# A change to a kernel

A Trainium2 kernel in Tile. Each change is traced through the code before it is run; then its result is given, and at the end why.

## The inputs

From the reference program:

~~~python
D_MODEL = 1024
BATCH = 1
SEQ = 1024
DEPTH = 1
CHUNK = 64
MIX_WIDTH = D_MODEL
CONV_WIDTH = MIX_WIDTH // 2
RET_WIDTH = MIX_WIDTH - CONV_WIDTH
RET_HEADS = 4
RET_HEAD_DIM = RET_WIDTH // RET_HEADS
CONV_KERNEL = 31
D_FF = 4 * D_MODEL
ROPE_BASE = 10000.0
EPS = 1e-6
IN_WIDTH = 2 * CONV_WIDTH + 4 * RET_WIDTH
kernel_name = "hybrid_conv_retention_encoder"
_first_inputs = setup_inputs
_narrow_inputs = setup_inputs
_drawn_inputs = setup_inputs
def setup_inputs(seed: int = 0) -> dict:
    key = jax.random.key(seed)
    ks = jax.random.split(key, 16)
    f32 = jnp.float32
    nrm = lambda k, shape, scale: jax.random.normal(k, shape, f32) * scale
    return {
        "x": nrm(ks[0], (BATCH, SEQ, D_MODEL), 1.0),
        "norm1_g": 1.0 + nrm(ks[1], (DEPTH, D_MODEL), 0.02),
        "w_in": nrm(ks[2], (DEPTH, D_MODEL, IN_WIDTH), D_MODEL ** -0.5),
        "conv_w": nrm(ks[3], (DEPTH, CONV_KERNEL, CONV_WIDTH), CONV_KERNEL ** -0.5),
        "conv_b": nrm(ks[4], (DEPTH, CONV_WIDTH), 0.02),
        "conv_ln_g": 1.0 + nrm(ks[5], (DEPTH, CONV_WIDTH), 0.02),
        "conv_ln_b": nrm(ks[6], (DEPTH, CONV_WIDTH), 0.02),
        "ret_norm_g": 1.0 + nrm(ks[7], (DEPTH, RET_WIDTH), 0.02),
        "w_out": nrm(ks[8], (DEPTH, MIX_WIDTH, D_MODEL), MIX_WIDTH ** -0.5),
        "norm2_g": 1.0 + nrm(ks[9], (DEPTH, D_MODEL), 0.02),
        "w_ff1": nrm(ks[10], (DEPTH, D_MODEL, D_FF), D_MODEL ** -0.5),
        "w_ff2": nrm(ks[11], (DEPTH, D_FF, D_MODEL), D_FF ** -0.5),
        "final_g": 1.0 + nrm(ks[12], (D_MODEL,), 0.02),
    }
def setup_inputs(seed=0):
    import zlib
    import numpy as np
    out = dict(_first_inputs(seed))
    spreads = {}
    factors = {'norm1_g': 2.859,
     'conv_b': 15.958,
     'conv_ln_g': 46.488,
     'conv_ln_b': 52.475,
     'ret_norm_g': 20.415,
     'norm2_g': 10.484,
     'final_g': 8.263}
    for name, (base, spread) in spreads.items():
        noise = np.random.default_rng([zlib.crc32(name.encode()), seed]).standard_normal(out[name].shape)
        drawn = base * np.exp(spread * noise) if base else spread * noise
        out[name] = __import__('jax').numpy.asarray(drawn.astype(out[name].dtype))
    for name, factor in factors.items():
        out[name] = (out[name] * factor).astype(out[name].dtype)
    return out
def setup_inputs(seed=0):
    out = dict(_narrow_inputs(seed))
    wider = {'conv_ln_g': 4.18, 'conv_ln_b': 3.82, 'ret_norm_g': 3.73, 'final_g': 3.23}
    for name, times in wider.items():
        mean = out[name].mean()
        out[name] = (mean + times * (out[name] - mean)).astype(out[name].dtype)
    return out
def setup_inputs(seed=0):
    import zlib
    import numpy as np
    out = dict(_drawn_inputs(seed))
    spreads = {}
    factors = {}
    for name, (base, spread) in spreads.items():
        noise = np.random.default_rng([zlib.crc32(name.encode()), seed]).standard_normal(out[name].shape)
        drawn = base * np.exp(spread * noise) if base else spread * noise
        out[name] = __import__('jax').numpy.asarray(drawn.astype(out[name].dtype))
    for name, factor in factors.items():
        out[name] = (out[name] * factor).astype(out[name].dtype)
    return out
~~~

## The kernel

This version passes the check below.

~~~python
from contextlib import ExitStack, contextmanager
import concourse.bass as bass
import concourse.tile as tile
from concourse import mybir
from concourse.masks import make_identity
from concourse._compat import with_exitstack
F32 = mybir.dt.float32
F32R = mybir.dt.float32r
BF16 = mybir.dt.bfloat16
AF = mybir.ActivationFunctionType
ALU = mybir.AluOpType
PSUM = bass.MemoryType.PSUM
P = 128
D = 1024
S = 1024
CW = 512
H = 4
KT = 31
PAD = KT - 1
CHUNK = 64
FF = 4096
EPS = 1e-6
ND = D // P
NB = S // P
NC = CW // P
NF = FF // P
HALF = 512
GB = 2
NG = NB // GB
WARM = 11
QUOTA = (4, 16, 11, 11, 13, 33, 22, 14)
@with_exitstack
def hybrid_layer_kernel(
    ctx: ExitStack,
    tc: tile.TileContext,
    x: bass.AP,
    x_cols: bass.AP,
    w_in: bass.AP,
    w_out: bass.AP,
    w1: bass.AP,
    w2: bass.AP,
    vecs: bass.AP,
    final_g: bass.AP,
    trig: bass.AP,
    decay: bass.AP,
    out: bass.AP,
):
    nc = tc.nc
    pool = lambda name, bufs, **kw: ctx.enter_context(tc.tile_pool(name=name, bufs=bufs, **kw))
    const = pool("const", 1)
    blkp = pool("blkp", NB)
    wp = pool("wp", 13)
    rawp = pool("rawp", 2)
    cp = pool("cp", 7)
    sp = pool("sp", 11)
    tiny = pool("tiny", 8)
    ps = pool("ps", 4, space=PSUM)
    pr = pool("pr", 4, space=PSUM)
    @contextmanager
    def background():
        kept = tc.cur_priority
        tc.cur_priority = kept + 1_000_000
        yield
        tc.cur_priority = kept
    ones = const.tile([P, P], F32, name="ones")
    nc.vector.memset(ones, 1.0)
    ident = const.tile([P, P], F32, name="ident")
    make_identity(nc, ident)
    mhalf = const.tile([P, H], F32, name="mhalf")
    nc.gpsimd.memset(mhalf, -0.5)
    eps1 = const.tile([P, 1], F32, name="eps1")
    nc.gpsimd.memset(eps1, EPS)
    minus1 = const.tile([P, 1], F32, name="minus1")
    nc.gpsimd.memset(minus1, -1.0)
    NV = vecs.shape[1]
    vec = const.tile([P, NV], F32, name="vec")
    o = 0
    cols = {}
    for nm, n in (("n1", ND), ("n2", ND), ("lg", NC), ("lb", NC), ("rg", NC), ("cb", NC), ("cw", NC * KT)):
        cols[nm] = o
        o += n
    col = lambda nm, i: vec[:, cols[nm] + i : cols[nm] + i + 1]
    trg = const.tile([P, 2, NB, 64], F32, name="trg")
    dec = const.tile([P, H * P + 2 * NB * H], F32, name="dec")
    mask = dec[:, 0 : H * P].rearrange("p (h t) -> p h t", h=H)
    vdec = dec[:, H * P : H * P + NB * H].rearrange("p (b h) -> p b h", b=NB)
    oeps = dec[:, H * P + NB * H :].rearrange("p (b h) -> p b h", b=NB)
    ordered = {mybir.EngineType.PE, mybir.EngineType.Activation, mybir.EngineType.DVE}
    def load_raw(src, spare=False):
        if spare:
            raw = cp.tile(list(src.shape), F32, tag="c", name="raw")
        else:
            raw = rawp.tile(list(src.shape), F32, tag="raw", name="raw")
        nc.sync.dma_start(raw, src)
        return raw
    def split_row(raw, w, i):
        nc.scalar.activation(w[:, 0, i], raw[:, i], AF.Copy)
        nc.vector.tensor_tensor(w[:, 1, i], raw[:, i], w[:, 0, i].bitcast(F32), ALU.subtract)
    def split(raw, scales):
        w = wp.tile([P, 2] + list(raw.shape[1:]), F32R, tag="w", name="w")
        for i in range(raw.shape[1]) if scales else [slice(None)]:
            if scales is None:
                split_row(raw, w, i)
            else:
                nc.scalar.activation(w[:, 0, i], raw[:, i], AF.Copy, scale=scales[i])
                nc.vector.scalar_tensor_tensor(
                    w[:, 1, i], raw[:, i], scales[i], w[:, 0, i].bitcast(F32), ALU.mult, ALU.subtract
                )
        return w
    def load_split(src, scales):
        return split(load_raw(src), scales)
    pe_log, tap_log = [], []
    def mm3(acc, lh, ll, rh, rl, first, last):
        nc.tensor.matmul(acc, lhsT=lh, rhs=rh, start=first, stop=False)
        nc.tensor.matmul(acc, lhsT=lh, rhs=rl, start=False, stop=False)
        pe_log.append(nc.tensor.matmul(acc, lhsT=ll, rhs=rh, start=False, stop=last))
    def rstd_of(var, scale, n=1):
        m = tiny.tile([P, H], F32, tag="m", name="m")
        nc.gpsimd.tensor_scalar(m[:, :n], var, scale, EPS, ALU.mult, ALU.add)
        r = tiny.tile([P, H], F32, tag="r", name="r")
        nc.gpsimd.tensor_tensor(r[:, :n], m[:, :n], mhalf[:, :n], ALU.pow)
        return r
    def mean_sq(src):
        tr = sp.tile([P, D], BF16, tag="s", name="trash")
        ss = tiny.tile([P, 1], F32, tag="ss1", name="ss")
        nc.scalar.activation(tr, src, AF.Square, scale=D**-0.5, accum_out=ss)
        return ss
    class Columns:
        def __init__(self):
            self.tiles = {}
        def new(self, h):
            for g in range(2):
                for k in range(2):
                    self.tiles[h, g, k] = wp.tile([P, 4, HALF], F32R, tag="w", name="cols")
        def quad(self, g, k, t):
            return self.tiles[t // 4, g, k][:, :, (t % 4) * P : (t % 4 + 1) * P]
        def block(self, d, k, t):
            return self.quad(d // 4, k, t)[:, d % 4]
        def half(self, d, k, h):
            return self.tiles[h, d // 4, k][:, d % 4]
    def columns_of(src, dst, t):
        if t % 4 == 0:
            dst.new(t // 4)
        for g in range(2):
            pt = pr.tile([P, 4, P], F32, tag="r", name="pt")
            for i in range(4):
                d = 4 * g + i
                nc.tensor.transpose(out=pt[:, i], in_=src[:, d * P : (d + 1) * P], identity=ident)
            split_evac(pt, dst.quad(g, 0, t), dst.quad(g, 1, t))
    def split_evac(src, hi, lo):
        nc.scalar.activation(hi, src, AF.Copy)
        nc.vector.tensor_tensor(lo, src, hi.bitcast(F32), ALU.subtract)
    blk = [blkp.tile([P, 2, CW], F32, tag="blk", name=f"blk{b}") for b in range(NB)]
    flat = lambda b: blk[b].rearrange("p n e -> p (n e)")
    hT = Columns()
    def chunk_w(c):
        return [load_split(w_in[c, i], None) for i in range(ND // 2)]
    def proj_tokens(w, b, acc, d, first, last):
        lh = hT.block(d, 0, b)
        ll = hT.block(d, 1, b)
        mm3(acc, lh, ll, w[d // 2][:, 0, d % 2], w[d // 2][:, 1, d % 2], first, last)
    def bank(i):
        if i % 2:
            return pr.tile([P, HALF], F32, tag="r", name="acc")
        return ps.tile([P, HALF], F32, tag="mm", name="acc")
    def proj_group(w, blocks, i=0):
        accs = [bank(i) for _ in blocks]
        for d in range(ND):
            for a, b in zip(accs, blocks):
                proj_tokens(w, b, a, d, d == 0, d == ND - 1)
        return accs
    r1 = {}
    def evac_v(b, acc):
        nc.vector.scalar_tensor_tensor(
            blk[b][:, 0].rearrange("p (h e) -> p h e", h=H),
            acc.rearrange("p (h e) -> p h e", h=H),
            r1[b],
            vdec[:, b].unsqueeze(2).broadcast_to([P, H, P]),
            ALU.mult,
            ALU.mult,
        )
    def split_cols(raw, dp, h):
        for i in range(2):
            split_col(raw, dp, h, i)
    def split_col(raw, dp, h, i):
        d = 2 * dp + i
        hi, lo = hT.half(d, 0, h), hT.half(d, 1, h)
        nc.scalar.activation(hi, raw[:, i], AF.Copy, scale=col("n1", d))
        nc.vector.scalar_tensor_tensor(lo, raw[:, i], col("n1", d), hi.bitcast(F32), ALU.mult, ALU.subtract)
    def stats(t):
        xt = cp.tile([P, D], F32, tag="c", name="xt")
        nc.sync.dma_start(xt, x[t * P : (t + 1) * P, :])
        r1[t] = const.tile([P, 1], F32, name=f"r1_{t}")
        m = tiny.tile([P, 1], F32, tag="nmr", name="m1")
        nc.gpsimd.tensor_tensor(m, mean_sq(xt), eps1, ALU.add)
        nc.gpsimd.tensor_tensor(r1[t], m, mhalf[:, 0:1], ALU.pow)
    def glu_accs(j):
        return [[bank(j) for _ in range(2)] for _ in range(2)]
    def glu_proj(w, j, accs, d, h):
        for q in range(2):
            lo = (2 * j + q) * P
            mm3(
                accs[q][h],
                w[d // 2][:, 0, d % 2, lo : lo + P],
                w[d // 2][:, 1, d % 2, lo : lo + P],
                hT.half(d, 0, h),
                hT.half(d, 1, h),
                d == 0,
                d == ND - 1,
            )
    glu, marks = [], []
    def glu_gate(accs):
        g = cp.tile([P, PAD + S], F32, tag="c", name="glu")
        nc.gpsimd.memset(g[:, 0:PAD], 0.0)
        for h in range(2):
            zg = sp.tile([P, HALF], F32, tag="s", name="zg")
            nc.vector.tensor_tensor(zg, accs[1][h], r1_row[h], ALU.mult)
            sg = sp.tile([P, HALF], F32, tag="s", name="sg")
            nc.scalar.activation(sg, zg, AF.Sigmoid)
            sr = sp.tile([P, HALF], F32, tag="s", name="sr")
            nc.gpsimd.tensor_tensor(sr, sg, r1_row[h], ALU.mult)
            nc.vector.tensor_tensor(g[:, PAD + h * HALF : PAD + (h + 1) * HALF], accs[0][h], sr, ALU.mult)
        glu.append(g)
        marks.append(len(pe_log))
    for h in range(2):
        hT.new(h)
    xc = [[cp.tile([P, 2, HALF], F32, tag="c", name="xcol") for _ in range(2)] for _ in range(ND // 2)]
    nc.sync.dma_start(vec, vecs)
    raws = [rawp.tile([P, 2, CW], F32, tag="raw", name="raw") for _ in range(ND // 2)]
    for i in range(2):
        nc.sync.dma_start(xc[0][0][:, i], x_cols[0, 0][:, i])
        nc.sync.dma_start(raws[0][:, i], w_in[1, 0][:, i])
    nc.sync.dma_start(xc[0][1], x_cols[0, 1])
    for i in range(1, ND // 2):
        nc.sync.dma_start(xc[i][0], x_cols[i, 0])
        nc.sync.dma_start(raws[i], w_in[1, i])
        nc.sync.dma_start(xc[i][1], x_cols[i, 1])
    w = []
    accs = glu_accs(0)
    with tc.manual_schedule(engines=ordered):
        idle = pr.tile([P, 4, P], F32, tag="r", name="idle")
        for i in range(WARM):
            nc.tensor.matmul(idle[:, i % 4], lhsT=ones, rhs=ones, start=True, stop=True)
        warm = tiny.tile([P, 1], F32, tag="ss1", name="warm")
        nc.scalar.activation(warm, mhalf[:, 0:1], AF.Square)
        for i in range(ND // 2):
            w.append(wp.tile([P, 2, 2, CW], F32R, tag="w", name="w"))
            for k in range(2):
                split_col(xc[i][0], i, 0, k)
                split_row(raws[i], w[i], k)
            split_cols(xc[i][1], i, 1)
            for h in range(2):
                for d in (2 * i, 2 * i + 1):
                    glu_proj(w, 0, accs, d, h)
    nc.sync.dma_start(dec, decay)
    for t in range(NB):
        stats(t)
    first, accs = accs, [[bank(1)], [bank(1)]]
    for d in range(ND):
        glu_proj(w, 1, accs, d, 0)
    r1_row = []
    for h in range(2):
        pb = pr.tile([P, 4, P], F32, tag="r", name="pb")
        for i in range(4):
            diag = sp.tile([P, P], F32, tag="s", name="diag")
            nc.gpsimd.tensor_scalar(diag, ident, r1[4 * h + i], None, ALU.mult)
            nc.tensor.matmul(pb[:, i], lhsT=ones, rhs=diag, start=True, stop=True)
        row = sp.tile([P, HALF], F32, tag="s", name="row")
        nc.scalar.activation(row, pb.rearrange("p i t -> p (i t)"), AF.Copy)
        r1_row.append(row)
    nc.sync.dma_start(trg, trig)
    glu_gate(first)
    wv = chunk_w(0)
    for q in range(2):
        accs[q].append(bank(1))
    for d in range(ND):
        glu_proj(w, 1, accs, d, 1)
    glu_gate(accs)
    def glu_tile(w, j):
        accs = glu_accs(j)
        for d in range(ND):
            for h in range(2):
                glu_proj(w, j, accs, d, h)
        return accs
    for g in range(NG):
        if g == NG - 1:
            w = chunk_w(2)
        pair = range(GB * g, GB * g + GB)
        for t, acc in zip(pair, proj_group(wv, pair, g)):
            evac_v(t, acc)
    marks.append(len(pe_log))
    for j in range(2):
        if j == 1:
            wk = chunk_w(3)
        glu_gate(glu_tile(w, j))
    ys = []
    with background():
        for c in range(NC):
            y = cp.tile([P, S], F32, tag="c", name="y")
            tap = lambda k: col("cw", c * KT + k)
            nc.scalar.activation(y, glu[c][:, 0:S], AF.Identity, bias=col("cb", c), scale=tap(0))
            for k in range(1, KT):
                tap_log.append(
                    nc.vector.scalar_tensor_tensor(y, glu[c][:, k : k + S], tap(k), y, ALU.mult, ALU.add)
                )
            ys.append(y)
    def rotary(b, acc, dst):
        a4 = acc.rearrange("p (h k f) -> p h k f", h=H, k=2)
        t1 = sp.tile([P, CW], F32, tag="s", name="t1")
        t2 = sp.tile([P, H, 2, 64], F32, tag="s", name="t2")
        cos = trg[:, 0, b].unsqueeze(1).broadcast_to([P, 2 * H, 64])
        sin = trg[:, 1, b].unsqueeze(1).broadcast_to([P, H, 64])
        nc.vector.scalar_tensor_tensor(
            t1.rearrange("p (k f) -> p k f", f=64), acc.rearrange("p (k f) -> p k f", f=64), r1[b], cos, ALU.mult, ALU.mult
        )
        for k in range(2):
            nc.vector.scalar_tensor_tensor(t2[:, :, k], a4[:, :, 1 - k], r1[b], sin, ALU.mult, ALU.mult)
        t14 = t1.rearrange("p (h k f) -> p h k f", h=H, k=2)
        d4 = dst.rearrange("p (h k f) -> p h k f", h=H, k=2)
        nc.vector.tensor_tensor(d4[:, :, 0], t14[:, :, 0], t2[:, :, 0], ALU.subtract)
        nc.vector.tensor_tensor(d4[:, :, 1], t14[:, :, 1], t2[:, :, 1], ALU.add)
    w = wk
    for g in range(2):
        if g == 1:
            wq = chunk_w(4)
        for b, acc in zip(range(4 * g, 4 * g + 4), proj_group(w, range(4 * g, 4 * g + 4), g)):
            rotary(b, acc, blk[b][:, 1])
    marks.append(len(pe_log))
    state = [None]
    pstate = pr.tile([P, H, P], F32, tag="r", name="pstate")
    def rotated(b, acc):
        qr = sp.tile([P, CW], F32, tag="s", name="qr")
        rotary(b, acc, qr)
        return qr
    def retention(b, qr):
        v = blk[b][:, 0].rearrange("p (h e) -> p h e", h=H)
        k = blk[b][:, 1].rearrange("p (h e) -> p h e", h=H)
        pk = pr.tile([P, H, P], F32, tag="r", name="pk")
        for h in range(H):
            nc.tensor.transpose(out=pk[:, h], in_=k[:, h], identity=ident)
        kT = sp.tile([P, H, P], F32, tag="s", name="kT")
        nc.scalar.activation(kT, pk, AF.Copy)
        pq = pr.tile([P, H, P], F32, tag="r", name="pq")
        for h in range(H):
            nc.tensor.transpose(out=pq[:, h], in_=qr[:, h * P : (h + 1) * P], identity=ident)
        qT = sp.tile([P, H, P], F32, tag="s", name="qT")
        nc.scalar.activation(qT, pq, AF.Copy)
        old = state[0]
        if b < NB - 1:
            for h in range(H):
                nc.tensor.matmul(
                    pstate[:, h], lhsT=k[:, h], rhs=v[:, h],
                    start=b == 0 and h == 0, stop=b == NB - 2, skip_group_check=True,
                )
            state[0] = sp.tile([P, H, P], F32, tag="s", name="state")
            nc.scalar.activation(state[0], pstate, AF.Copy)
        yield
        psc = pr.tile([P, H, P], F32, tag="r", name="psc")
        for h in range(H):
            nc.tensor.matmul(psc[:, h], lhsT=kT[:, h], rhs=qT[:, h], start=True, stop=True)
        sT = sp.tile([P, H, P], F32, tag="s", name="sT")
        nc.vector.tensor_tensor(sT, psc, mask, ALU.mult)
        yield
        po = pr.tile([P, H, P], F32, tag="r", name="po")
        for h in range(H):
            nc.tensor.matmul(po[:, h], lhsT=sT[:, h], rhs=v[:, h], start=True, stop=old is None)
            if old is not None:
                nc.tensor.matmul(po[:, h], lhsT=qT[:, h], rhs=old[:, h], start=False, stop=True)
        ss = tiny.tile([P, H], F32, tag="ss", name="sso")
        tr = sp.tile([P, H, P], BF16, tag="s", name="trash")
        for h in range(H):
            nc.scalar.activation(tr[:, h], po[:, h], AF.Square, scale=P**-0.5, accum_out=ss[:, h : h + 1])
        m = tiny.tile([P, H], F32, tag="m", name="mo")
        nc.gpsimd.tensor_tensor(m, ss, oeps[:, b], ALU.add)
        r = tiny.tile([P, H], F32, tag="r", name="ro")
        nc.gpsimd.tensor_tensor(r, m, mhalf, ALU.pow)
        for h in range(H):
            nc.scalar.activation(v[:, h], po[:, h], AF.Copy, scale=r[:, h : h + 1])
        yield
    def retain(waiting):
        runs = [retention(b, qr) for b, qr in waiting]
        for _ in range(3):
            for run in runs:
                next(run)
    waiting = []
    for g in range(NG):
        if g == NG - 1:
            wg = chunk_w(5)
        blocks = range(GB * g, GB * g + GB)
        accs = proj_group(wq, blocks)
        retain(waiting)
        waiting = [(b, rotated(b, acc)) for b, acc in zip(blocks, accs)]
    marks.append(len(pe_log))
    def load_wo(first, scales):
        return [
            load_split(w_out[first + c].unsqueeze(1), [col("rg", c)] if scales else None) for c in range(NC)
        ]
    def out_proj(wo, mh, ml):
        accs = []
        for n in range(2):
            acc = ps.tile([P, HALF], F32, tag="mm", name="acc")
            for c in range(NC):
                mm3(
                    acc, mh[:, c], ml[:, c],
                    wo[c][:, 0, 0, n * HALF : (n + 1) * HALF],
                    wo[c][:, 1, 0, n * HALF : (n + 1) * HALF],
                    c == 0, c == NC - 1,
                )
            accs.append(acc)
        return accs
    def split_tiles(src):
        mh = sp.tile([P, NC, P], F32R, tag="s", name="mh")
        ml = sp.tile([P, NC, P], F32R, tag="s", name="ml")
        split_evac(src, mh, ml)
        return mh, ml
    def ret_side(b):
        xr = [sp.tile([P, HALF], F32, tag="s", name="xr") for _ in range(2)]
        for n in range(2):
            nc.sync.dma_start(xr[n], x[b * P : (b + 1) * P, n * HALF : (n + 1) * HALF])
        pt = pr.tile([P, NC, P], F32, tag="r", name="pt")
        for c in range(NC):
            nc.tensor.transpose(out=pt[:, c], in_=blk[b][:, 0, c * P : (c + 1) * P], identity=ident)
        return split_tiles(pt), xr
    rsides = {}
    for g in range(NG):
        if g == NG - 1:
            wo = load_wo(NC, True)
        blocks = range(GB * g, GB * g + GB)
        accs = proj_group(wg, blocks)
        retain(waiting)
        waiting = []
        for b, acc in zip(blocks, accs):
            sg = sp.tile([P, CW], F32, tag="s", name="sg")
            nc.scalar.activation(sg, acc, AF.Silu, scale=r1[b])
            nc.vector.tensor_tensor(blk[b][:, 0], blk[b][:, 0], sg, ALU.mult)
            if b in (4, 5):
                rsides[b - 4] = ret_side(b - 4)
    normed, sides = {}, {}
    def conv_norm(b):
        py = pr.tile([P, NC, P], F32, tag="r", name="py")
        for c in range(NC):
            nc.tensor.transpose(out=py[:, c], in_=ys[c][:, b * P : (b + 1) * P], identity=ident)
        st = tiny.tile([P, 6], F32, tag="st", name="st")
        nc.vector.bn_stats(st, py.rearrange("p c e -> p (c e)"))
        mv = tiny.tile([P, 2], F32, tag="mv", name="mv")
        nc.vector.bn_aggr(mv, st)
        r = rstd_of(mv[:, 1:2], 1.0)
        yn = sp.tile([P, CW], F32, tag="s", name="yn")
        nmr = tiny.tile([P, 1], F32, tag="nmr", name="nmr")
        nc.gpsimd.tensor_scalar(nmr, mv[:, 0:1], r[:, 0:1], -1.0, ALU.mult, ALU.mult)
        nc.scalar.activation(
            yn, py.rearrange("p c e -> p (c e)"), AF.Identity, bias=nmr[:, 0:1], scale=r[:, 0:1]
        )
        normed[b] = yn
    def conv_side(b):
        yn = normed.pop(b)
        pt = pr.tile([P, NC, P], F32, tag="r", name="pt")
        for c in range(NC):
            nc.tensor.transpose(out=pt[:, c], in_=yn[:, c * P : (c + 1) * P], identity=ident)
        a = sp.tile([P, NC, P], F32, tag="s", name="a")
        for c in range(NC):
            nc.scalar.activation(a[:, c], pt[:, c], AF.Silu, bias=col("lb", c), scale=col("lg", c))
        sides[b] = split_tiles(a)
    marks.append(len(pe_log))
    for b in range(NB):
        if b + 2 < NB:
            rsides[b + 2] = ret_side(b + 2)
        if b == NB - 2:
            woa = load_wo(0, False)
        if b >= NB - 3:
            conv_norm(b - (NB - 3))
        if b >= NB - 2:
            conv_side(b - (NB - 2))
        (mh, ml), xr = rsides.pop(b)
        for n, acc in enumerate(out_proj(wo, mh, ml)):
            nc.vector.tensor_tensor(blk[b][:, n], acc, xr[n], ALU.add)
    marks.append(len(pe_log))
    i = 0
    for (a, b), n in zip(zip(marks, marks[1:]), QUOTA):
        for j in range(n):
            if i < len(tap_log):
                pe = pe_log[min(a + (b - a) * j // n, len(pe_log) - 1)]
                tc.add_manual_dep(
                    tap_log[i].ins if hasattr(tap_log[i], "ins") else tap_log[i],
                    (pe.ins if hasattr(pe, "ins") else pe).name,
                    mybir.DependencyInfo(mybir.DependencyClass.NoSync, mybir.DependencyReason.DATA),
                    reason="VectorE's time goes to the matmuls first",
                )
            i += 1
    h2T = Columns()
    r2 = {}
    for b in range(NB):
        if b + 3 < NB:
            conv_norm(b + 3)
        if b + 2 < NB:
            conv_side(b + 2)
        if b >= 1:
            columns_of(flat(b - 1), h2T, b - 1)
        for n, acc in enumerate(out_proj(woa, *sides.pop(b))):
            nc.vector.tensor_tensor(blk[b][:, n], acc, blk[b][:, n], ALU.add)
        r2[b] = const.tile([P, 1], F32, name=f"r2_{b}")
        m = tiny.tile([P, 1], F32, tag="nmr", name="m2")
        nc.gpsimd.tensor_tensor(m, mean_sq(flat(b)), eps1, ALU.add)
        nc.gpsimd.tensor_tensor(r2[b], m, minus1, ALU.pow)
    hid = {}
    def load_split1(f):
        return split(load_raw(w1[f]), [col("n2", d) for d in range(ND)])
    def ff1_half(f, w, h):
        acc = pr.tile([P, HALF], F32, tag="r", name="acc1")
        for d in range(ND):
            mm3(
                acc, w[:, 0, d], w[:, 1, d],
                h2T.half(d, 0, h),
                h2T.half(d, 1, h),
                d == 0, d == ND - 1,
            )
        rl = sp.tile([P, HALF], F32, tag="s", name="rl")
        nc.scalar.activation(rl, acc, AF.Relu)
        sq = sp.tile([P, HALF], F32, tag="s", name="sq")
        nc.vector.scalar_tensor_tensor(sq, acc, 0.0, rl, ALU.max, ALU.mult)
        hi, lo = hid[f]
        sl = slice(h * HALF, (h + 1) * HALF)
        split_evac(sq, hi[:, sl], lo[:, sl])
    def new_hid(f):
        hid[f] = (
            cp.tile([P, S], F32R, tag="c", name="hid_h"),
            cp.tile([P, S], F32R, tag="c", name="hid_l"),
        )
    def ff1(f):
        w = load_split1(f)
        new_hid(f)
        for h in range(2):
            ff1_half(f, w, h)
    fg = [sp.tile([P, HALF], F32, tag="s", name="fg") for _ in range(2)]
    for n in range(2):
        nc.sync.dma_start(fg[n], final_g[n * HALF : (n + 1) * HALF].partition_broadcast(P))
    def ff2_piece(w, fs, b, lo, hi):
        acc = ps.tile([P, hi - lo], F32, tag="mm", name="acc2")
        for i, f in enumerate(fs):
            h, l = hid[f]
            mm3(
                acc, h[:, b * P : (b + 1) * P], l[:, b * P : (b + 1) * P],
                w[i][:, 0, 0, lo:hi],
                w[i][:, 1, 0, lo:hi],
                i == 0, i == len(fs) - 1,
            )
        xb = flat(b)[:, lo:hi]
        nc.vector.scalar_tensor_tensor(xb, acc, r2[b], xb, ALU.mult, ALU.add)
        return xb
    def w2_of(fs):
        return [load_split(w2[f].unsqueeze(1), None) for f in fs]
    def ff2(fs):
        w = w2_of(fs)
        for b in range(NB):
            for n in range(2):
                ff2_piece(w, fs, b, n * HALF, (n + 1) * HALF)
    def store(b, r, gained=None, halves=(1, 0)):
        for n in halves:
            ot = sp.tile([P, HALF], F32, tag="s", name="ot")
            if gained is None:
                nc.vector.scalar_tensor_tensor(ot, blk[b][:, n], r, fg[n], ALU.mult, ALU.mult)
            elif n:
                nc.vector.tensor_scalar(ot, gained[n], r, None, ALU.mult)
            else:
                nc.scalar.activation(ot, gained[n], AF.Copy, scale=r)
            nc.sync.dma_start(out[b * P : (b + 1) * P, n * HALF : (n + 1) * HALF], ot)
    def ff2_last(fs):
        w = w2_of(fs)
        rs = []
        for b in range(NB):
            last = b == NB - 1
            cuts = [0, HALF, D - HALF // 2, D] if last else [0, HALF, D]
            var = eps1
            for i, (lo, hi) in enumerate(zip(cuts, cuts[1:])):
                xb = ff2_piece(w, fs, b, lo, hi)
                tr = sp.tile([P, HALF], BF16, tag="s", name="trash")
                ss = tiny.tile([P, 1], F32, tag="ss1", name="ss")
                nc.scalar.activation(tr[:, : hi - lo], xb, AF.Square, scale=D**-0.5, accum_out=ss)
                more = tiny.tile([P, 1], F32, tag="nmr", name="var")
                nc.gpsimd.tensor_tensor(more, var, ss, ALU.add)
                var = more
                if i == 0 and b > 0:
                    store(b - 1, rs[b - 1], halves=(1,) if last else (1, 0))
                if last and i == 0:
                    gained = [sp.tile([P, HALF], F32, tag="s", name="gained") for _ in range(2)]
                    nc.gpsimd.tensor_tensor(gained[0], xb, fg[0], ALU.mult)
            r = tiny.tile([P, 1], F32, tag="r1", name="r")
            nc.gpsimd.tensor_tensor(r, var, mhalf[:, 0:1], ALU.pow)
            rs.append(r)
        store(NB - 2, rs[NB - 2], halves=(0,))
        nc.vector.tensor_tensor(gained[1], blk[NB - 1][:, 1], fg[1], ALU.mult)
        store(NB - 1, r, gained)
    ws = [load_split1(f) for f in range(2)]
    for f in range(2):
        new_hid(f)
    for h in range(2):
        for f in range(2):
            ff1_half(f, ws[f], h)
            if h == 0:
                if f == 0:
                    columns_of(flat(NB - 1), h2T, NB - 1)
    cuts = [0] + list(range(3, NF - 3, 2)) + [NF - 3, NF]
    groups = [list(range(a, b)) for a, b in zip(cuts, cuts[1:])]
    for f in groups[0][2:]:
        ff1(f)
    for i, fs in enumerate(groups[:-1]):
        nxt = groups[i + 1]
        if i > 0:
            ff1(nxt[0])
        ff2(fs)
        for f in nxt[i > 0 :]:
            ff1(f)
    ff2_last(groups[-1])
def _constants():
    import numpy as np
    e = -np.arange(0, P, 2, dtype=np.float64) / P
    inv = (10000.0**e).astype(np.float32)
    ang = (np.arange(S, dtype=np.float32)[:, None] * inv[None, :]).astype(np.float32).astype(np.float64)
    trig = np.stack([np.cos(ang), np.sin(ang)]).astype(np.float32)
    trig = trig.reshape(2, NB, P, 64).transpose(2, 0, 1, 3)
    lg = np.log(1.0 - 2.0 ** (-5.0 - np.arange(H)))
    i = np.arange(P, dtype=np.float64)
    s, t = i[:, None], i[None, :]
    d = np.where(s // CHUNK == t // CHUNK, np.abs(t - s), t - s)
    seen = (s // CHUNK) <= (t // CHUNK)
    dec = np.zeros((P, H * P + 2 * NB * H))
    for h in range(H):
        dec[:, h * P : (h + 1) * P] = np.where(seen, np.exp(lg[h] * (d - (t - s))), 0.0)
        for b in range(NB):
            dec[:, H * P + b * H + h] = np.exp(lg[h] * (P - 1 - i - P * b))
            dec[:, H * P + (NB + b) * H + h] = EPS * P * np.exp(-2.0 * lg[h] * (P * (b - 1) + i + 1))
    return np.ascontiguousarray(trig), dec.astype(np.float32)
def kernel(x, norm1_g, w_in, conv_w, conv_b, conv_ln_g, conv_ln_b, ret_norm_g, w_out, norm2_g, w_ff1, w_ff2, final_g):
    import numpy as np
    import concourse.bacc as bacc
    from concourse.bass_utils import run_bass_kernel_spmd as run
    pcol = lambda v: np.asarray(v).reshape(-1, P).T
    wi = np.asarray(w_in)[0]
    q0 = 2 * CW
    chunks = [wi[:, q0 + 2 * CW : q0 + 3 * CW]]
    for c in range(2):
        for_a = [wi[:, (2 * c + j) * P : (2 * c + j + 1) * P] for j in range(2)]
        for_g = [wi[:, CW + (2 * c + j) * P : CW + (2 * c + j + 1) * P] for j in range(2)]
        chunks.append(np.concatenate([for_a[0], for_g[0], for_a[1], for_g[1]], axis=1))
    chunks += [wi[:, q0 + CW : q0 + 2 * CW], wi[:, q0 : q0 + CW], wi[:, q0 + 3 * CW : q0 + 4 * CW]]
    trig, decay = _constants()
    cw = np.asarray(conv_w)[0].T.reshape(NC, P, KT).transpose(1, 0, 2).reshape(P, NC * KT)
    arrays = {
        "x": np.asarray(x)[0],
        "x_cols": np.asarray(x)[0].reshape(2, HALF, ND // 2, 2, P).transpose(2, 0, 4, 3, 1),
        "w_in": np.stack(chunks).reshape(6, ND // 2, 2, P, CW).transpose(0, 1, 3, 2, 4),
        "w_out": np.asarray(w_out)[0].reshape(2 * NC, P, D),
        "w1": np.asarray(w_ff1)[0].reshape(ND, P, NF, P).transpose(2, 1, 0, 3),
        "w2": np.asarray(w_ff2)[0].reshape(NF, P, D),
        "vecs": np.concatenate(
            [pcol(norm1_g), pcol(norm2_g), pcol(conv_ln_g), pcol(conv_ln_b), pcol(ret_norm_g), pcol(conv_b), cw], axis=1
        ),
        "final_g": np.asarray(final_g),
        "trig": trig,
        "decay": decay,
    }
    nc = bacc.Bacc("TRN2", target_bir_lowering=False, num_devices=1)
    ins, args = {}, []
    for name, a in arrays.items():
        a = np.ascontiguousarray(a)
        ins[f"in_{name}_dram"] = a
        args.append(nc.dram_tensor(f"in_{name}_dram", a.shape, mybir.dt.from_np(a.dtype), kind="ExternalInput").ap())
    args.append(nc.dram_tensor("out_0_dram", (S, D), F32, kind="ExternalOutput").ap())
    with tile.TileContext(nc) as tc:
        hybrid_layer_kernel(tc, *args)
    r = run(nc, [ins], core_ids=[0])
    return r.results[0]["out_0_dram"].reshape(1, S, D)
~~~

## The check

Each version is built for the chip and then run in the instruction-level simulator with its race detector on. The run must end, and the outputs must be finite and agree with the reference within bounds. A version can fail by a data race, a semaphore race, a deadlock, NaN or inf, wrong values, a read of memory that it has not written, or a refusal by the build. The simulator fills memory that was never written with NaN and refuses most reads of bytes that still belong to an earlier tile. Tile gives a tile its slot at its first write; tiles of one tag take their slots in the order in which the code first writes them, while other ready work may be reordered; a deadlock over slots is found when the kernel is built.

## Change 1, to the kernel above

~~~diff
--- before.py
+++ after.py
@@ -29,6 +29,7 @@
 NG = NB // GB
 WARM = 11
 QUOTA = (4, 16, 11, 11, 13, 33, 22, 14)
+NPAIR = NF // 2
 @with_exitstack
 def hybrid_layer_kernel(
     ctx: ExitStack,
@@ -54,6 +55,9 @@
     cp = pool("cp", 7)
     sp = pool("sp", 11)
     tiny = pool("tiny", 8)
+    xd = pool("xd", 1, space=bass.MemoryType.DRAM)
+    tabs_scope = tc.tile_pool(name="tabs", bufs=1)
+    tabs = tabs_scope.__enter__()
     ps = pool("ps", 4, space=PSUM)
     pr = pool("pr", 4, space=PSUM)
     @contextmanager
@@ -70,8 +74,6 @@
     nc.gpsimd.memset(mhalf, -0.5)
     eps1 = const.tile([P, 1], F32, name="eps1")
     nc.gpsimd.memset(eps1, EPS)
-    minus1 = const.tile([P, 1], F32, name="minus1")
-    nc.gpsimd.memset(minus1, -1.0)
     NV = vecs.shape[1]
     vec = const.tile([P, NV], F32, name="vec")
     o = 0
@@ -80,8 +82,8 @@
         cols[nm] = o
         o += n
     col = lambda nm, i: vec[:, cols[nm] + i : cols[nm] + i + 1]
-    trg = const.tile([P, 2, NB, 64], F32, name="trg")
-    dec = const.tile([P, H * P + 2 * NB * H], F32, name="dec")
+    trg = tabs.tile([P, 2, NB, 64], F32, name="trg")
+    dec = tabs.tile([P, H * P + 2 * NB * H], F32, name="dec")
     mask = dec[:, 0 : H * P].rearrange("p (h t) -> p h t", h=H)
     vdec = dec[:, H * P : H * P + NB * H].rearrange("p (b h) -> p b h", b=NB)
     oeps = dec[:, H * P + NB * H :].rearrange("p (b h) -> p b h", b=NB)
@@ -110,10 +112,11 @@
     def load_split(src, scales):
         return split(load_raw(src), scales)
     pe_log, tap_log = [], []
-    def mm3(acc, lh, ll, rh, rl, first, last):
-        nc.tensor.matmul(acc, lhsT=lh, rhs=rh, start=first, stop=False)
-        nc.tensor.matmul(acc, lhsT=lh, rhs=rl, start=False, stop=False)
-        pe_log.append(nc.tensor.matmul(acc, lhsT=ll, rhs=rh, start=False, stop=last))
+    def mm3(acc, lh, ll, rh, rl, first, last, loose=False):
+        kw = dict(skip_group_check=True) if loose else {}
+        nc.tensor.matmul(acc, lhsT=lh, rhs=rh, start=first, stop=False, **kw)
+        nc.tensor.matmul(acc, lhsT=lh, rhs=rl, start=False, stop=False, **kw)
+        pe_log.append(nc.tensor.matmul(acc, lhsT=ll, rhs=rh, start=False, stop=last, **kw))
     def rstd_of(var, scale, n=1):
         m = tiny.tile([P, H], F32, tag="m", name="m")
         nc.gpsimd.tensor_scalar(m[:, :n], var, scale, EPS, ALU.mult, ALU.add)
@@ -487,73 +490,277 @@
                     reason="VectorE's time goes to the matmuls first",
                 )
             i += 1
-    h2T = Columns()
-    r2 = {}
+    h2, stash = {}, {}
+    for j in range(2):
+        for k in range(2):
+            stash[k, j] = xd.tile([P, 4, HALF], F32, name=f"stash{k}{j}")
+    n2row = cp.tile([P, D], F32, tag="c", name="n2row")
+    for g in range(2):
+        pb = pr.tile([P, 4, P], F32, tag="r", name="pb")
+        for i in range(4):
+            diag = sp.tile([P, P], F32, tag="s", name="diag")
+            nc.gpsimd.tensor_scalar(diag, ident, col("n2", 4 * g + i), None, ALU.mult)
+            nc.tensor.matmul(pb[:, i], lhsT=ones, rhs=diag, start=True, stop=True)
+        nc.scalar.activation(n2row[:, g * HALF : (g + 1) * HALF], pb.rearrange("p i t -> p (i t)"), AF.Copy)
+    def normed_columns(b, r):
+        xn = cp.tile([P, D], F32, tag="c", name="xn")
+        nc.vector.scalar_tensor_tensor(xn, flat(b), r, n2row, ALU.mult, ALU.mult)
+        j, t = divmod(b, 4)
+        cols = slice(t * P, (t + 1) * P)
+        for k in range(2):
+            if t == 0:
+                h2[k, j] = [wp.tile([P, 4, HALF], F32R, tag="w", name="h2") for _ in range(2)]
+            pt = pr.tile([P, 4, P], F32, tag="r", name="pt")
+            for i in range(4):
+                d = 4 * k + i
+                nc.tensor.transpose(out=pt[:, i], in_=xn[:, d * P : (d + 1) * P], identity=ident)
+            split_evac(pt, h2[k, j][0][:, :, cols], h2[k, j][1][:, :, cols])
+            full = sp.tile([P, 4, P], F32, tag="s", name="full")
+            nc.scalar.activation(full, pt, AF.Copy)
+            nc.sync.dma_start(stash[k, j][:, :, cols], full)
+    rn = {}
     for b in range(NB):
         if b + 3 < NB:
             conv_norm(b + 3)
         if b + 2 < NB:
             conv_side(b + 2)
         if b >= 1:
-            columns_of(flat(b - 1), h2T, b - 1)
+            normed_columns(b - 1, rn.pop(b - 1))
         for n, acc in enumerate(out_proj(woa, *sides.pop(b))):
             nc.vector.tensor_tensor(blk[b][:, n], acc, blk[b][:, n], ALU.add)
-        r2[b] = const.tile([P, 1], F32, name=f"r2_{b}")
         m = tiny.tile([P, 1], F32, tag="nmr", name="m2")
         nc.gpsimd.tensor_tensor(m, mean_sq(flat(b)), eps1, ALU.add)
-        nc.gpsimd.tensor_tensor(r2[b], m, minus1, ALU.pow)
-    hid = {}
-    def load_split1(f):
-        return split(load_raw(w1[f]), [col("n2", d) for d in range(ND)])
-    def ff1_half(f, w, h):
-        acc = pr.tile([P, HALF], F32, tag="r", name="acc1")
-        for d in range(ND):
-            mm3(
-                acc, w[:, 0, d], w[:, 1, d],
-                h2T.half(d, 0, h),
-                h2T.half(d, 1, h),
-                d == 0, d == ND - 1,
-            )
+        rn[b] = tiny.tile([P, 1], F32, tag="r1", name="rn")
+        nc.gpsimd.tensor_tensor(rn[b], m, mhalf[:, 0:1], ALU.pow)
+    tabs_scope.__exit__(None, None, None)
+    hx = pool("hx", 1)
+    NAMES = ("M1", "M2", "M6", "M5", "M7", "M3", "M4")
+    def sums_of(new, a11, a12, a21, a22):
+        s = [new(i) for i in range(4)]
+        nc.vector.tensor_tensor(s[0], a21, a22, ALU.add)
+        nc.vector.tensor_tensor(s[1], s[0], a11, ALU.subtract)
+        nc.vector.tensor_tensor(s[2], a11, a21, ALU.subtract)
+        nc.vector.tensor_tensor(s[3], a12, s[1], ALU.subtract)
+        return s
+    def load_pair(p):
+        raw = []
+        for i in range(2):
+            r = rawp.tile([P, ND, P], F32, tag="raw", name="raw")
+            nc.sync.dma_start(r, w1[2 * p + i])
+            raw.append(r)
+        return raw
+    def split_pairs(raw):
+        hi = cp.tile(list(raw.shape), F32R, tag="c", name="w1h")
+        lo = cp.tile(list(raw.shape), F32R, tag="c", name="w1l")
+        split_evac(raw, hi, lo)
+        return hi, lo
+    def prep_pair(p):
+        raw = [r.rearrange("p (k d) f -> p k d f", k=2) for r in load_pair(p)]
+        ops = {}
+        hi, lo = split_pairs(raw[0])
+        for k, nm in enumerate(("M1", "M2")):
+            ops[nm] = hi[:, k], lo[:, k]
+        t12 = cp.tile([P, 2, 4, P], F32, tag="c", name="t12")
+        t34 = cp.tile([P, 2, 4, P], F32, tag="c", name="t34")
+        sums_of(lambda i: (t12 if i < 2 else t34)[:, i % 2], raw[0][:, 0], raw[0][:, 1], raw[1][:, 0], raw[1][:, 1])
+        a22 = [sp.tile([P, 4, P], F32R, tag="s", name="a22") for _ in range(2)]
+        split_evac(raw[1][:, 1], *a22)
+        ops["M4"] = a22
+        for t, names in ((t12, ("M5", "M6")), (t34, ("M7", "M3"))):
+            hi, lo = split_pairs(t)
+            for k, nm in enumerate(names):
+                ops[nm] = hi[:, k], lo[:, k]
+        return ops
+    xs = {}
+    def keep(p, name, t):
+        nc.sync.dma_start(xs[p][name], t)
+    def square(src, rl=None):
+        t = sp.tile([P, HALF], F32, tag="s", name="hid")
+        if rl is None:
+            rl = src
+        nc.vector.scalar_tensor_tensor(t, src, 0.0, rl, ALU.max, ALU.mult)
+        return t
+    def relu(acc):
         rl = sp.tile([P, HALF], F32, tag="s", name="rl")
         nc.scalar.activation(rl, acc, AF.Relu)
-        sq = sp.tile([P, HALF], F32, tag="s", name="sq")
-        nc.vector.scalar_tensor_tensor(sq, acc, 0.0, rl, ALU.max, ALU.mult)
-        hi, lo = hid[f]
-        sl = slice(h * HALF, (h + 1) * HALF)
-        split_evac(sq, hi[:, sl], lo[:, sl])
-    def new_hid(f):
-        hid[f] = (
-            cp.tile([P, S], F32R, tag="c", name="hid_h"),
-            cp.tile([P, S], F32R, tag="c", name="hid_l"),
-        )
-    def ff1(f):
-        w = load_split1(f)
-        new_hid(f)
-        for h in range(2):
-            ff1_half(f, w, h)
+        return rl
+    def keep_operands(p, c11, c12, c21, c22):
+        s = sums_of(lambda i: sp.tile([P, HALF], F32, tag="s", name="xsum"), c11, c21, c12, c22)
+        for name, t in zip(("M1", "M2", "M6", "M5", "M7", "M3", "M4"), (c11, c21, s[1], s[0], s[2], s[3], c22)):
+            keep(p, name, t)
+    def new_operands(p):
+        u, s = divmod(p, 2)
+        if p == NPAIR - 1:
+            return
+        if s == 0:
+            n = 1 if p == NPAIR - 2 else 2
+            for name in NAMES:
+                xs[u, name] = xd.tile([P, n, HALF], F32, name=f"x{u}{name}")
+        xs[p] = {name: xs[u, name][:, s] for name in NAMES}
+    def plain_pair(p):
+        w = [split_pairs(r) for r in load_pair(p)]
+        yield
+        c = {}
+        for i in range(2):
+            for j in range(2):
+                acc = bank(i + j)
+                for d in range(ND):
+                    k, e = divmod(d, 4)
+                    mm3(acc, w[i][0][:, d], w[i][1][:, d], h2[k, j][0][:, e], h2[k, j][1][:, e], d == 0, d == ND - 1)
+                c[i, j] = square(acc, relu(acc))
+        keep_operands(p, c[0, 0], c[0, 1], c[1, 0], c[1, 1])
+    def strassen_pair(p, a, b):
+        def product(acc, name, first, last):
+            for d in range(4):
+                mm3(
+                    acc, a[name][0][:, d], a[name][1][:, d], b[name][0][:, d], b[name][1][:, d],
+                    first and d == 0, last and d == 3, loose=True,
+                )
+        def copy(acc):
+            t = sp.tile([P, HALF], F32, tag="s", name="part")
+            nc.scalar.activation(t, acc, AF.Copy)
+            return t
+        def plus(acc, t):
+            nc.vector.tensor_tensor(t, acc, t, ALU.add)
+            return t
+        pa = ps.tile([P, HALF], F32, tag="mm", name="pa")
+        product(pa, "M1", True, False)
+        m1 = copy(pa)
+        pb = pr.tile([P, HALF], F32, tag="r", name="pb")
+        product(pb, "M2", True, True)
+        c11 = square(plus(pb, m1))
+        product(pa, "M6", False, False)
+        u2 = copy(pa)
+        pb = pr.tile([P, HALF], F32, tag="r", name="pb")
+        product(pb, "M5", True, False)
+        m5 = copy(pb)
+        product(pa, "M7", False, False)
+        c22 = square(plus(pa, m5))
+        product(pb, "M3", False, True)
+        c12 = square(plus(pb, u2))
+        product(pa, "M4", False, True)
+        c21 = square(pa, relu(pa))
+        if p < NPAIR - 1:
+            keep_operands(p, c11, c12, c21, c22)
+        else:
+            for i, row in enumerate(((c11, c12), (c21, c22))):
+                for j, t in enumerate(row):
+                    nc.sync.dma_start(last_hid[i][:, j * HALF : (j + 1) * HALF], t)
+    last_hid = [xd.tile([P, S], F32, name=f"hid{i}") for i in range(2)]
+    for p in range(NPAIR):
+        new_operands(p)
+    plain = plain_pair(0)
+    next(plain)
+    normed_columns(NB - 1, rn.pop(NB - 1))
+    def column_tile(dt, name):
+        return wp.tile([P, 4, HALF], dt, tag="w", name=name)
+    def split_columns(t):
+        hl = [column_tile(F32R, "t") for _ in range(2)]
+        split_evac(t, *hl)
+        return hl
+    for _ in plain:
+        pass
+    bf = {}
+    for k, j in ((0, 0), (0, 1), (1, 1)):
+        bf[k, j] = column_tile(F32, "bf")
+        nc.sync.dma_start(bf[k, j], stash[k, j])
+        if (k, j) == (0, 1):
+            t1 = bf[0, 0]
+            nc.vector.tensor_tensor(t1, bf[0, 1], t1, ALU.subtract)
+            hb = {"M1": h2[0, 0], "M2": h2[1, 0], "M3": h2[1, 1], "M5": split_columns(t1)}
+    t2 = t1
+    nc.vector.tensor_tensor(t2, bf[1, 1], t1, ALU.subtract)
+    hb["M6"] = split_columns(t2)
+    t3 = bf[0, 1]
+    nc.vector.tensor_tensor(t3, bf[1, 1], t3, ALU.subtract)
+    hb["M7"] = [column_tile(F32R, "t"), hx.tile([P, 4, HALF], F32R, name="tx")]
+    split_evac(t3, *hb["M7"])
+    t4 = [cp.tile([P, 2, HALF], F32, tag="c", name="t4") for _ in range(2)]
+    for i in range(2):
+        nc.sync.dma_start(t4[i], stash[1, 0][:, 2 * i : 2 * i + 2])
+        nc.vector.tensor_tensor(t4[i], t4[i], t2[:, 2 * i : 2 * i + 2], ALU.subtract)
+    hb["M4"] = [column_tile(F32R, "t") for _ in range(2)]
+    for i in range(2):
+        split_evac(t4[i], *(t[:, 2 * i : 2 * i + 2] for t in hb["M4"]))
+    for p in range(1, NPAIR):
+        strassen_pair(p, prep_pair(p), hb)
+    units = [(2 * u, 2 * u + 1) for u in range(NPAIR // 2 - 1)] + [(NPAIR - 2,)]
+    groups = [units[i : i + 2] for i in range(0, len(units), 2)]
+    add_to = {
+        "M1": ("a", [(0, 0)]),
+        "M5": ("b", [(1, 1)]),
+        "M6": ("a", [(0, 1)]),
+        "M3": ("b", [(0, 1)]),
+        "M7": ("a", [(1, 1)]),
+        "M2": ("c", [(0, 0)]),
+        "M4": ("a", [(1, 0)]),
+    }
+    FIRST, LAST = ("M1", "M5", "M2"), ("M4", "M3", "M2")
+    def split_unit(src, n):
+        w = wp.tile([P, 2, n, HALF], F32R, tag="w", name="w")
+        split_evac(src, w[:, 0], w[:, 1])
+        return w
+    def ff2_group(group):
+        raws, sums, acc = {}, {}, {}
+        for name in ("M1", "M5", "M6", "M3", "M7", "M2", "M4"):
+            lane, dst = add_to[name]
+            if name in FIRST:
+                pl, tag = (ps, "mm") if lane == "a" else (pr, "r")
+                acc[lane] = [pl.tile([P, HALF], F32, tag=tag, name="acc2") for _ in range(4)]
+            for i, unit in enumerate(group):
+                n = len(unit)
+                if name == "M1":
+                    raws[i] = [wp.tile([P, n, D], F32, tag="w", name="w2raw") for _ in range(2)]
+                    for k in range(2):
+                        for s, p in enumerate(unit):
+                            nc.sync.dma_start(raws[i][k][:, s], w2[2 * p + k])
+                y = lambda k, j: raws[i][k][:, :, j * HALF : (j + 1) * HALF]
+                new = lambda: cp.tile([P, n, HALF], F32, tag="c", name="ysum")
+                if name == "M5":
+                    sums[i] = new()
+                    nc.vector.tensor_tensor(sums[i], y(0, 1), y(0, 0), ALU.subtract)
+                elif name == "M6":
+                    nc.vector.tensor_tensor(sums[i], y(1, 1), sums[i], ALU.subtract)
+                elif name == "M7":
+                    t3 = new()
+                    nc.vector.tensor_tensor(t3, y(1, 1), y(0, 1), ALU.subtract)
+                elif name == "M4":
+                    nc.vector.tensor_tensor(sums[i], y(1, 0), sums[i], ALU.subtract)
+                src = {"M1": lambda: y(0, 0), "M2": lambda: y(1, 0), "M3": lambda: y(1, 1), "M7": lambda: t3}
+                yw = split_unit(src.get(name, lambda: sums[i])(), n)
+                xr = rawp.tile([P, n, HALF], F32, tag="raw", name="xr")
+                nc.sync.dma_start(xr, xs[unit[0] // 2, name])
+                xw = split_unit(xr, n)
+                for s in range(n):
+                    for r in range(4):
+                        mm3(
+                            acc[lane][r],
+                            xw[:, 0, s, r * P : (r + 1) * P], xw[:, 1, s, r * P : (r + 1) * P],
+                            yw[:, 0, s], yw[:, 1, s],
+                            name in FIRST and i == 0 and s == 0,
+                            name in LAST and i == len(group) - 1 and s == n - 1,
+                            loose=True,
+                        )
+            for i, j in dst:
+                for r in range(4):
+                    t = blk[4 * i + r][:, j]
+                    nc.vector.tensor_tensor(t, acc[lane][r], t, ALU.add)
+    for group in groups:
+        ff2_group(group)
     fg = [sp.tile([P, HALF], F32, tag="s", name="fg") for _ in range(2)]
     for n in range(2):
         nc.sync.dma_start(fg[n], final_g[n * HALF : (n + 1) * HALF].partition_broadcast(P))
-    def ff2_piece(w, fs, b, lo, hi):
+    def ff2_piece(w, x, b, lo, hi):
         acc = ps.tile([P, hi - lo], F32, tag="mm", name="acc2")
-        for i, f in enumerate(fs):
-            h, l = hid[f]
+        for i in range(2):
             mm3(
-                acc, h[:, b * P : (b + 1) * P], l[:, b * P : (b + 1) * P],
-                w[i][:, 0, 0, lo:hi],
-                w[i][:, 1, 0, lo:hi],
-                i == 0, i == len(fs) - 1,
+                acc, x[i][:, 0, 0, b * P : (b + 1) * P], x[i][:, 1, 0, b * P : (b + 1) * P],
+                w[i][:, 0, 0, lo:hi], w[i][:, 1, 0, lo:hi],
+                i == 0, i == 1,
             )
         xb = flat(b)[:, lo:hi]
-        nc.vector.scalar_tensor_tensor(xb, acc, r2[b], xb, ALU.mult, ALU.add)
+        nc.vector.tensor_tensor(xb, acc, xb, ALU.add)
         return xb
-    def w2_of(fs):
-        return [load_split(w2[f].unsqueeze(1), None) for f in fs]
-    def ff2(fs):
-        w = w2_of(fs)
-        for b in range(NB):
-            for n in range(2):
-                ff2_piece(w, fs, b, n * HALF, (n + 1) * HALF)
     def store(b, r, gained=None, halves=(1, 0)):
         for n in halves:
             ot = sp.tile([P, HALF], F32, tag="s", name="ot")
@@ -564,15 +771,16 @@
             else:
                 nc.scalar.activation(ot, gained[n], AF.Copy, scale=r)
             nc.sync.dma_start(out[b * P : (b + 1) * P, n * HALF : (n + 1) * HALF], ot)
-    def ff2_last(fs):
-        w = w2_of(fs)
+    def ff2_last():
+        w = [load_split(w2[NF - 2 + i].unsqueeze(1), None) for i in range(2)]
+        x = [load_split(last_hid[i].unsqueeze(1), None) for i in range(2)]
         rs = []
         for b in range(NB):
             last = b == NB - 1
             cuts = [0, HALF, D - HALF // 2, D] if last else [0, HALF, D]
             var = eps1
             for i, (lo, hi) in enumerate(zip(cuts, cuts[1:])):
-                xb = ff2_piece(w, fs, b, lo, hi)
+                xb = ff2_piece(w, x, b, lo, hi)
                 tr = sp.tile([P, HALF], BF16, tag="s", name="trash")
                 ss = tiny.tile([P, 1], F32, tag="ss1", name="ss")
                 nc.scalar.activation(tr[:, : hi - lo], xb, AF.Square, scale=D**-0.5, accum_out=ss)
@@ -590,27 +798,7 @@
         store(NB - 2, rs[NB - 2], halves=(0,))
         nc.vector.tensor_tensor(gained[1], blk[NB - 1][:, 1], fg[1], ALU.mult)
         store(NB - 1, r, gained)
-    ws = [load_split1(f) for f in range(2)]
-    for f in range(2):
-        new_hid(f)
-    for h in range(2):
-        for f in range(2):
-            ff1_half(f, ws[f], h)
-            if h == 0:
-                if f == 0:
-                    columns_of(flat(NB - 1), h2T, NB - 1)
-    cuts = [0] + list(range(3, NF - 3, 2)) + [NF - 3, NF]
-    groups = [list(range(a, b)) for a, b in zip(cuts, cuts[1:])]
-    for f in groups[0][2:]:
-        ff1(f)
-    for i, fs in enumerate(groups[:-1]):
-        nxt = groups[i + 1]
-        if i > 0:
-            ff1(nxt[0])
-        ff2(fs)
-        for f in nxt[i > 0 :]:
-            ff1(f)
-    ff2_last(groups[-1])
+    ff2_last()
 def _constants():
     import numpy as np
     e = -np.arange(0, P, 2, dtype=np.float64) / P
~~~

### Trace

1. Hunks in order.
 - `NPAIR = 16`.
 - DRAM pool `xd`. Pool `tabs` is opened after `tiny` and receives `trg` and `dec`. `minus1` is removed.
 - `mm3` gains `loose`.
 - `h2T` and `r2` are replaced by `n2row` (cp), `h2` (wp, 8 tiles), `stash` (DRAM), `rn` (tiny tag `r1`).
 - `tabs` is closed and `hx` (one 8 KiB tile) opened.
 - FF1 becomes one plain pair plus 15 Strassen pairs. Hidden operands go to DRAM tiles `xs`, and the last pair to `last_hid`.
 - FF2 becomes four `ff2_group` calls over seven products, using four `ps` and four `pr` banks. `ff2_last` handles the last pair.

2. Removed names. `minus1` fed only `r2`, and `r2` only the old `ff2_piece`; the new one ends in `tensor_tensor(xb, acc, xb, ALU.add)`. The r2 = 1/(mean+eps) factor moves in front of the squared ReLU: `xn = flat(b) * rn * n2row` with `rn` = (mean+eps)^-0.5. Squaring a ReLU of r·z gives r² times, so the value matches. `n2row` is `ones^T diag(n2)`, that is n2[d] on every partition. Inside `normed_columns`, `cols` is local, so `col` still sees its dictionary.

3. FF1 algebra. a_ik is f block i by d half k; b_kj is d half k by token half j.
 - `sums_of` gives S1=a21+a22, S2=S1-a11, S3=a11-a21, S4=a12-S2. `t12` holds S1,S2 named M5,M6; `t34` holds S3,S4 named M7,M3.
 - Right sides: M5 is b12-b11, M6 is b22-T1, M7 is b22-b12, M4 is b21-T2; M1, M2, M3 take h2[0,0], h2[1,0], h2[1,1].
 - c11=M1+M2. `pa` becomes U2=M1+M6 and is copied, then U3=U2+M7, and c22=U3+M5. `pb` is M5+M3 and plus u2 gives c12. `pa`+M4 gives c21. All are Winograd's identities, with the M4 sign matching T4=b21-T2.

4. FF2 algebra. The left matrix is token half by f block, so a12 is c21 and a21 is c12; the call `sums_of(..., c11, c21, c12, c22)` does that swap. Order M1, M5, M6, M3, M7, M2, M4:
 - (0,0) gets M1 and M2;
 - (0,1) gets U2 and M5+M3;
 - (1,1) gets M5 and U3;
 - (1,0) gets U3+M4.
 Destination `blk[4 * i + r][:, j]` has i as token half. Right sides are y00, y10, y11, y01-y00, y11-T1, y11-y01, y10-T2. This closes.

5. Indices. Units: (0,1) ... (12,13), then (14,): eight units, four groups, the last group holding (12,13) and (14,). For p=14, u=7, s=0, n=1; p=15 returns early and goes to `last_hid`, consumed with `w2[30]`, `w2[31]`. `xs[unit[0] // 2, name]` for (14,) is x7. Both slices of each two-pair tile are written by `keep` for p=2u and 2u+1. Every f block is used once.

6. PSUM. Is reading `pa` between M1 and M6 safe? The Trainium skill's PSUM page allows a synchronised read of a partial sum in mid-group, and in this kernel, whose transposes are all F32, only a `first_mm` in the same bank clears bits. `pa` and each `pb` have their own banks; `product(pa, "M6", False, False)` therefore adds. Tile serialises the ScalarE or VectorE read against the PE writes. In `ff2_group`, lane a holds four `ps`; lane b holds four `pr` from M5 through M3's adds, and lane c's M2 comes two products later and reuses them. `start` fires once per bank (i=0, s=0), the r loop being over different banks. M2 is in both FIRST and LAST, with stop on the last unit. Closed.

7. wp, 13 slots of 8 KiB. At b=5 of the norm loop there are 4 `woa` and 8 `h2`: 12. After `woa`, 8 `h2` remain; first writes are bf00, bf01, two M5 tiles, bf11: 13. The two M6 tiles then need slots, and h2[0,1] is not in `hb`; its last reader is `plain_pair`, which needs no further wp slot, so two come free. Now 6+7=13. M7's high half needs one: bf11's last read is t3's subtraction, traced before it. M7's low half sits in `hx`. M4's two take bf01 (after M7's split) and bf00 (after `t4`). Final: 6+2+2+1+2=13. No cycle. `ff2_group` needs 4 raw plus pairs of splits, after the Strassen tiles die.

8. cp, 7 slots. In the norm loop: 4 `ys`, `n2row`, `xn`. `n2row` follows y3, which takes glu[0]'s slot; glu[1] frees as the taps finish, and the taps depend only on matmuls traced earlier. `prep_pair`: w1h, w1l, t12, t34, M5/M6 high and low make 6; M7/M3 high is 7, and its low half takes t12's slot, already split. The next pair's first tile takes t34's, and its second waits for M2 of the running pair, which waits on nothing later. Widths: 4096 bytes inside 4216. Closed.

9. sp, 11 slots. Norm loop peak: two finished sides (4), yn(b+2), yn(b+3), a, mh, ml: 9, then `full` twice and trash, with yn and a already releasable. Strassen: a22 pair, then m1, c11, u2, m5, c22, c12, rl, c21; m1 dies at c11's square, m5 at c22's, u2 at c12's. The four xsum join four c's: 8. Closed. rawp holds two raws per pair; tiny `r1` holds one or two `rn`, later eight `r`.

10. SBUF bytes per partition: does `hx` fit? const: 512+512+32+32+640 (vec, 156 columns = 624)+256 (r1) = 1984. blk 32768; wp 106496; rawp 8192; cp 7×4224=29568; sp 22528; tiny 8 tags×8×32=2048. Sum 203584. With tabs (4096+2304): 209984. After its close, with hx: 211776. The SBUF page of the Trainium skill gives about 208 KiB usable: about 1,200 bytes remain. `tabs` is the last SBUF pool opened before `hx` (ps and pr are PSUM), so its range is the top one. The old kernel used 210272. It fits, with a thin margin.

11. Does `hx` overwrite live tables? `trg`'s last reader is the last `rotary`, `dec`'s the last `retention`; both feed `blk` long before M7's split, and the overlap is a dependency through released slots.

12. DRAM round trips. `stash[k, j][:, :, cols]` gets four writes per tile from `full`; bf reads come after normed_columns(7) in the code. DMAs on one queue are not ordered by it, as the DMA page of the Trainium skill warns, so the semaphore must come from Tile's access history. These are pool tiles with read-after-write edges, so the load waits on all four. `xs` and `last_hid` have the same form. Names are unique per tile, and bufs=1 does not alias them.

13. Operand legality. GpSimd touches only `ident`, `vec`, `rn`-type SBUF tiles. VectorE instructions have at most one PSUM input: `square(acc, relu(acc))`, `plus(acc, t)`, and the lane adds all pair PSUM with SBUF. Matmul operands are F32R tiles written as F32R by `split_evac`; `diag` and `ones` are F32 as a pair. `last_hid[i].unsqueeze(1)` gives [128,1,1024] to `load_split`, the shape `w2[f].unsqueeze(1)` has.

14. Precision. Winograd over 3-term splits adds a few fp32-level cancellations of like-sized sums; one level only, so error stays small.

15. Weighing. No fault is established. The riskiest new access is M7's low half in `hx` above a nearly full SBUF, closed by `tabs_scope.__exit__(None, None, None)` and the 211776-byte sum; next is the DRAM round trip, closed by the tile dependency. The forecast is a pass, the remaining doubt being the space limit and builder handling of DRAM tiles.

Verdict before the run: it passes the check (chance of passing: 80 in 100).

### Result

The version passed the check. It also gave the right result on a Trainium2 chip.

## Why change 1 passed

A near version deadlocked:

~~~text
DeadlockException: Deadlock detected!
Tile t_3688 (needed by I-3690, InstTensorTensor from kernel.py::155) is waiting for a slot of tag 'w' of pool 'wp' (bufs=13); all of that tag's slots are held by bf_3670, bf_3672, h2_2931, h2_2932, h2_2943, h2_2944, h2_3282, h2_3283, t_3675, t_3676, t_3682, t_3683, t_3687.
Tile raw_3994 (needed by I-3995, InstDMACopy from kernel.py::549) is waiting for a slot of tag 'raw' (without tag= or offset=, a tile's tag is its name) of pool 'rawp' (bufs=2); all of that tag's slots are held by raw_3847, raw_3992.
[cut]
~~~

From that version to this one:

~~~diff
--- before.py
+++ after.py
@@ -662,5 +662,5 @@
         pass
     bf = {}
-    for k, j in ((0, 0), (0, 1), (1, 1), (1, 0)):
+    for k, j in ((0, 0), (0, 1), (1, 1)):
         bf[k, j] = column_tile(F32, "bf")
         nc.sync.dma_start(bf[k, j], stash[k, j])
@@ -669,15 +669,18 @@
             nc.vector.tensor_tensor(t1, bf[0, 1], t1, ALU.subtract)
             hb = {"M1": h2[0, 0], "M2": h2[1, 0], "M3": h2[1, 1], "M5": split_columns(t1)}
-        elif (k, j) == (1, 1):
-            t2 = t1
-            nc.vector.tensor_tensor(t2, bf[1, 1], t1, ALU.subtract)
-            hb["M6"] = split_columns(t2)
-            t3 = bf[0, 1]
-            nc.vector.tensor_tensor(t3, bf[1, 1], t3, ALU.subtract)
-            hb["M7"] = split_columns(t3)
-    t4 = bf[1, 0]
-    nc.vector.tensor_tensor(t4, t4, t2, ALU.subtract)
-    hb["M4"] = [column_tile(F32R, "t"), hx.tile([P, 4, HALF], F32R, name="tx")]
-    split_evac(t4, *hb["M4"])
+    t2 = t1
+    nc.vector.tensor_tensor(t2, bf[1, 1], t1, ALU.subtract)
+    hb["M6"] = split_columns(t2)
+    t3 = bf[0, 1]
+    nc.vector.tensor_tensor(t3, bf[1, 1], t3, ALU.subtract)
+    hb["M7"] = [column_tile(F32R, "t"), hx.tile([P, 4, HALF], F32R, name="tx")]
+    split_evac(t3, *hb["M7"])
+    t4 = [cp.tile([P, 2, HALF], F32, tag="c", name="t4") for _ in range(2)]
+    for i in range(2):
+        nc.sync.dma_start(t4[i], stash[1, 0][:, 2 * i : 2 * i + 2])
+        nc.vector.tensor_tensor(t4[i], t4[i], t2[:, 2 * i : 2 * i + 2], ALU.subtract)
+    hb["M4"] = [column_tile(F32R, "t") for _ in range(2)]
+    for i in range(2):
+        split_evac(t4[i], *(t[:, 2 * i : 2 * i + 2] for t in hb["M4"]))
     for p in range(1, NPAIR):
         strassen_pair(p, prep_pair(p), hb)
~~~

The tightest place is pool `wp`, 13 slots. After M6's split the holders are six `h2` tiles kept in `hb`, three `bf` tiles, two M5 and two M6 tiles: 13. M7's high half takes the slot that `bf[1, 1]` leaves after t3's subtraction.

The near version then asked `wp` for M7's low half through `hb["M7"] = split_columns(t3)`. Its message names that state: six `h2`, `bf_3670` and `bf_3672`, and t_3675, t_3676, t_3682, t_3683, t_3687, with t_3688 waiting. By count and order the two `bf` are likely t2 and t3. t3 is freed only by the split that needs t_3688, and t2 only by t4, later in the code. The `raw` wait likely follows from it.

Here M7's low half is `hx.tile([P, 4, HALF], F32R, name="tx")`, so the split runs and frees `bf[0, 1]`. Holding t4 in `cp` matters too. With `bf[1, 0]` in `wp`, six `h2`, five split tiles and that `bf` would leave one slot for M4's two tiles (not run). With `cp`, `bf[0, 0]` is freed after t4's subtractions and M4 gets both.

The deciding rule, from the message and the code: a tile's first write waits for a slot, and the slot it needs must not be one freed only by work behind that wait.

The trace in hindsight. Step 7 decided it: its count of 13 and its placing of M7's low half in `hx` match the near version's holders. Step 10's sums recount to 203584 and 211776, with about 1,200 bytes left, and the result settles that space doubt and the DRAM-tile handling. Step 13 is false in "GpSimd touches only `ident`, `vec`, `rn`-type SBUF tiles": GpSimd also runs `nc.gpsimd.tensor_tensor(gained[0], xb, fg[0], ALU.mult)`, on `blk` and `sp` tiles, all in SBUF. Its "written as F32R by `split_evac`" is too wide as well: the operands of `ff2_last` come from `load_split`, which writes their F32R tiles in `split_row`. Step 15 ranks space and `hx` over the slot order, which was the closer call. Steps 11 and 12 rest on Tile's handling of released slots and DRAM tiles, which the printed code does not show.

To carry over. When operand tiles are rebuilt in place inside a full pool, list the holders at each first write and check that the slot it needs is freed by work that does not itself need that write; here a high and low split pair was one slot short until one half moved to another pool.
